# A change to a kernel

A Trainium2 kernel in Tile. Each change is traced through the code before it is run; then its result is given, and at the end why.

## The reference

~~~python
import jax, jax.numpy as jnp
from jax import lax
import numpy as np
D_MODEL = 1024
BATCH = 1
SEQ = 2048
DEPTH = 1
HEAD_DIM = 64
MIX_WIDTH = D_MODEL
FOX_HEADS = (MIX_WIDTH // 2) // HEAD_DIM
SWA_Q_HEADS = (MIX_WIDTH // 2) // HEAD_DIM
SWA_KV_HEADS = 2
SWA_GROUP = SWA_Q_HEADS // SWA_KV_HEADS
WINDOW = 128
Q_BLOCK = 128
ROPE_THETA = 10000.0
RMS_EPS = 1e-6
FOX_W = FOX_HEADS * HEAD_DIM
SWA_W = SWA_Q_HEADS * HEAD_DIM
SWA_KV_W = SWA_KV_HEADS * HEAD_DIM
IN_SIZES = (FOX_W, FOX_W, FOX_W, FOX_HEADS, FOX_W, SWA_W, SWA_KV_W, SWA_KV_W, SWA_W)
IN_WIDTH = FOX_W * 4 + FOX_HEADS + SWA_W * 2 + SWA_KV_W * 2
kernel_name = "hybrid_fox_swa_sink_parallel_heads"
def rms_norm(x, g):
    xf = x.astype(jnp.float32)
    y = xf * lax.rsqrt(jnp.mean(xf * xf, axis=-1, keepdims=True) + RMS_EPS)
    return (y * g.astype(jnp.float32)).astype(x.dtype)
def rope(x, positions):
    half = HEAD_DIM // 2
    inv_freq = ROPE_THETA ** (-jnp.arange(half, dtype=jnp.float32) / half)
    ang = positions.astype(jnp.float32)[..., None] * inv_freq
    cos = jnp.cos(ang)[:, :, None, :]
    sin = jnp.sin(ang)[:, :, None, :]
    xf = x.astype(jnp.float32)
    x1, x2 = xf[..., :half], xf[..., half:]
    return jnp.concatenate([x1 * cos - x2 * sin, x2 * cos + x1 * sin], axis=-1).astype(x.dtype)
def forgetting_attention(q, k, v, f_logit):
    B, S, H, d = q.shape
    nb = S // Q_BLOCK
    cum = jnp.cumsum(jax.nn.log_sigmoid(f_logit.astype(jnp.float32)), axis=1)
    cum = cum.transpose(0, 2, 1)
    kh = k.transpose(0, 2, 1, 3)
    vh = v.transpose(0, 2, 1, 3)
    q_blocks = q.transpose(0, 2, 1, 3).reshape(B, H, nb, Q_BLOCK, d).transpose(2, 0, 1, 3, 4)
    c_blocks = cum.reshape(B, H, nb, Q_BLOCK).transpose(2, 0, 1, 3)
    key_pos = jnp.arange(S)
    scale = d ** -0.5
    def one_block(args):
        qb, cb, n = args
        s = jnp.einsum('bhqd,bhkd->bhqk', qb, kh, preferred_element_type=jnp.float32) * scale
        s = s + cb[..., None] - cum[:, :, None, :]
        q_pos = n * Q_BLOCK + jnp.arange(Q_BLOCK)
        causal = key_pos[None, :] <= q_pos[:, None]
        s = jnp.where(causal, s, -jnp.inf)
        p = jax.nn.softmax(s, axis=-1)
        return jnp.einsum('bhqk,bhkd->bhqd', p.astype(vh.dtype), vh)
    out = lax.map(one_block, (q_blocks, c_blocks, jnp.arange(nb)))
    return out.transpose(1, 0, 3, 2, 4).reshape(B, S, H * d)
def sliding_window_sink_attention(q, k, v, sinks):
    B, S, _, d = q.shape
    nb = S // Q_BLOCK
    qb = q.reshape(B, nb, Q_BLOCK, SWA_KV_HEADS, SWA_GROUP, d)
    def with_prev(t):
        t = t.reshape(B, nb, Q_BLOCK, SWA_KV_HEADS, d)
        prev = jnp.pad(t[:, :-1], ((0, 0), (1, 0), (0, 0), (0, 0), (0, 0)))
        return jnp.concatenate([prev, t], axis=2)
    kk, vv = with_prev(k), with_prev(v)
    s = jnp.einsum('bnqhgd,bnshd->bnhgqs', qb, kk, preferred_element_type=jnp.float32) * (d ** -0.5)
    i = jnp.arange(Q_BLOCK)[:, None]
    j = jnp.arange(2 * Q_BLOCK)[None, :]
    rel = i + Q_BLOCK - j
    band = (rel >= 0) & (rel < WINDOW)
    valid_blk = (jnp.arange(nb)[:, None, None] > 0) | (j[None] >= Q_BLOCK)
    mask = band[None] & valid_blk
    s = jnp.where(mask[None, :, None, None], s, -jnp.inf)
    sink = jnp.broadcast_to(
        sinks.astype(jnp.float32).reshape(SWA_KV_HEADS, SWA_GROUP)[None, None, :, :, None, None],
        s.shape[:-1] + (1,))
    p = jax.nn.softmax(jnp.concatenate([s, sink], axis=-1), axis=-1)[..., :-1]
    out = jnp.einsum('bnhgqs,bnshd->bnqhgd', p.astype(vv.dtype), vv)
    return out.reshape(B, S, SWA_Q_HEADS * d)
def setup_inputs(seed: int = 0) -> dict:
    key = jax.random.key(seed)
    ks = jax.random.split(key, 12)
    x = jax.random.normal(ks[0], (BATCH, SEQ, D_MODEL), jnp.float32)
    c = jax.random.normal(ks[1], (BATCH, D_MODEL), jnp.float32)
    positions = jnp.broadcast_to(jnp.arange(SEQ, dtype=jnp.int32)[None, :], (BATCH, SEQ))
    w_ada = jax.random.normal(ks[2], (DEPTH, D_MODEL, 3 * D_MODEL), jnp.float32) * (0.5 * D_MODEL ** -0.5)
    b_ada = jax.random.normal(ks[3], (DEPTH, 3 * D_MODEL), jnp.float32) * 0.02
    g_pre = 1.0 + 0.1 * jax.random.normal(ks[4], (DEPTH, D_MODEL), jnp.float32)
    w_in = jax.random.normal(ks[5], (DEPTH, D_MODEL, IN_WIDTH), jnp.float32) * D_MODEL ** -0.5
    b_fgate = jax.random.uniform(ks[6], (DEPTH, FOX_HEADS), jnp.float32, 1.0, 4.0)
    sinks = jax.random.normal(ks[7], (DEPTH, SWA_Q_HEADS), jnp.float32)
    w_out = jax.random.normal(ks[8], (DEPTH, MIX_WIDTH, D_MODEL), jnp.float32) * MIX_WIDTH ** -0.5
    g_post = 1.0 + 0.1 * jax.random.normal(ks[9], (DEPTH, D_MODEL), jnp.float32)
    return {"x": x, "c": c, "positions": positions, "w_ada": w_ada, "b_ada": b_ada,
            "g_pre": g_pre, "w_in": w_in, "b_fgate": b_fgate, "sinks": sinks,
            "w_out": w_out, "g_post": g_post}
def reference(x, c, positions, w_ada, b_ada, g_pre, w_in, b_fgate, sinks, w_out, g_post):
    B, S, _ = x.shape
    split_points = [int(v) for v in np.cumsum(IN_SIZES)[:-1]]
    for l in range(DEPTH):
        mod = jax.nn.silu(c) @ w_ada[l] + b_ada[l]
        shift, scale, gate = jnp.split(mod, 3, axis=-1)
        h = rms_norm(x, g_pre[l]) * (1.0 + scale[:, None, :]) + shift[:, None, :]
        proj = h @ w_in[l]
        qa, ka, va, fa, za, qb, kb, vb, zb = jnp.split(proj, split_points, axis=-1)
        oa = forgetting_attention(
            qa.reshape(B, S, FOX_HEADS, HEAD_DIM),
            ka.reshape(B, S, FOX_HEADS, HEAD_DIM),
            va.reshape(B, S, FOX_HEADS, HEAD_DIM),
            fa + b_fgate[l])
        oa = oa * jax.nn.silu(za)
        qb = rope(qb.reshape(B, S, SWA_Q_HEADS, HEAD_DIM), positions)
        kb = rope(kb.reshape(B, S, SWA_KV_HEADS, HEAD_DIM), positions)
        ob = sliding_window_sink_attention(qb, kb, vb.reshape(B, S, SWA_KV_HEADS, HEAD_DIM), sinks[l])
        ob = ob * jax.nn.silu(zb)
        y = jnp.concatenate([oa, ob], axis=-1) @ w_out[l]
        x = x + gate[:, None, :] * rms_norm(y, g_post[l])
    return x
_drawn_inputs = setup_inputs
def setup_inputs(seed=0):
    import zlib
    import numpy as np
    out = dict(_drawn_inputs(seed))
    spreads = {}
    factors = {'sinks': 8.0}
    for name, (base, spread) in spreads.items():
        noise = np.random.default_rng([zlib.crc32(name.encode()), seed]).standard_normal(out[name].shape)
        drawn = base * np.exp(spread * noise) if base else spread * noise
        out[name] = __import__('jax').numpy.asarray(drawn.astype(out[name].dtype))
    for name, factor in factors.items():
        out[name] = (out[name] * factor).astype(out[name].dtype)
    return out
~~~

## The kernel

This version passes the check below. Parts that the changes do not touch are left out, as marked.

~~~python
import math
from contextlib import ExitStack
import concourse.bass as bass
import concourse.tile as tile
from concourse import mybir
from concourse.bass_isa import ReduceOp
# ... lines 7 to 13 stand in the diff
AF = mybir.ActivationFunctionType
ALU = mybir.AluOpType
AX = mybir.AxisListType
P = 128
S = 2048
D = 1024
KT = D // P
NB = S // P
CH = 512
# ... lines 23 to 27 left out
VB = P + 8
# ... lines 29 to 52 left out
):
    nc = tc.nc
    V, A, G, PE, SP = nc.vector, nc.scalar, nc.gpsimd, nc.tensor, nc.sync
    xs, os_ = x[0], out[0]
    w_ada0, w_in0, w_out0 = w_ada[0], w_in[0], w_out[0]
# ... lines 58 to 61 left out
    ps_bk = bkx.enter_context(tc.tile_pool(name="ps_bk", bufs=1, space=PSUM, reuse_waits="tile"))
    psx = ExitStack()
    ps_x = psx.enter_context(tc.tile_pool(name="ps_x", bufs=5, space=PSUM, reuse_waits="tile"))
    const = ctx.enter_context(tc.tile_pool(name="const", bufs=1))
    small = ctx.enter_context(tc.tile_pool(name="small", bufs=4))
    o_d = [dram.tile([CH, D], F32, name=f"o_d{t}") for t in range(NCH)]
    z_d = dram.tile([KT, P, S], F32, name="z_d")
    mx_d = [dram.tile([P, 1], F32, name=f"mx_d{n}") for n in range(3)]
    def sm(n, tag):
        return small.tile([P, n], F32, tag=tag, name=tag)
    def pow2_floor(dst, src, bits_tag):
        t = sm(1, bits_tag)
        V.tensor_scalar(t[:], src, 1.0e-30, None, op0=ALU.max)
        V.tensor_scalar(dst.bitcast(I32), t[:].bitcast(I32), 0x7F800000, None, op0=ALU.bitwise_and)
    def rsqrt_mean(dst, ss, n):
        v = sm(n, "rs_v")
        V.tensor_scalar(v[:], ss, 1.0 / D, EPS, op0=ALU.mult, op1=ALU.add)
        y = sm(n, "rs_y")
# ... lines 80 to 93 stand in the diff
    wpool = right.enter_context(tc.tile_pool(name="wpool", bufs=2, side="right"))
    wpq = right.enter_context(tc.tile_pool(name="wpq", bufs=1, side="right"))
    mxp = right.enter_context(tc.tile_pool(name="mxp", bufs=3, side="right"))
    early = ExitStack()
    def early_pool(name, bufs):
        return early.enter_context(tc.tile_pool(name=name, bufs=bufs, side="right", reuse_waits="tile"))
    xin, hst, vbw = early_pool("xin", 4), early_pool("hst", 3), early_pool("vbw", 1)
    trig = early_pool("trig", 1)
    swx = ExitStack()
    swc = swx.enter_context(tc.tile_pool(name="swc", bufs=1))
    hT = [hpool.tile([P, 2, KT, CH], F16, name=f"hT{i}") for i in range(NCH)]
    cosT = swc.tile([P, S], F32, name="cosT")
    sinT = swc.tile([P, S], F32, name="sinT")
    pH = const.tile([P, 1], F32, name="pH")
    Gp = const.tile([P, KT], F32, name="Gp")
    Shp = const.tile([P, KT], F32, name="Shp")
    ident = const.tile([P, P], F32, name="ident")
    identb = const.tile([P, P], BF16, name="identb")
    identh = const.tile([P, P], F16, name="identh")
    dmaskT = const.tile([P, P], BF16, name="dmaskT")
    lift = const.tile([P, 1], F32, name="lift")
    pfl = const.tile([P, 1], F32, name="pfl")
    csum = const.tile([P, 8, NB], F32, name="csum")
    dmask = const.tile([P, P], BF16, name="dmask")
    triu = const.tile([P, P], F32, name="triu")
    ones = const.tile([P, P], F32, name="ones")
    sil = const.tile([P, KT], F32, name="sil")
    kf = const.tile([P, 1], F32, name="kf")
    mxs = const.tile([P, 3], F32, name="mxs")
# ... lines 123 to 128 stand in the diff
        return kap
    bk = [ps_bk.tile([P, CH], F32, name=f"bk{n}") for n in range(3)]
    held, order_ = set(), [0, 1, 2]
    def bank(hold=False):
        n = next(n for n in order_ if n not in held)
        order_.remove(n)
        order_.append(n)
        if hold:
            held.add(n)
        return n
    def release(n):
        held.discard(n)
        order_.remove(n)
        order_.append(n)
    late = []
    def after(n, f):
        late.append([n, f])
# ... lines 146 to 152 left out
    first = ("kb", "vb", "zb0")
    def w_load(key, pieces):
        width = VB if key == "vb" else P
        raw = (vbw if key == "vb" else wpool).tile([P, KT, width], F32, tag="wraw", name=f"wr_{key}")
        o = 0
        for col0, n in pieces:
            G.dma_start(raw[:, :, o:o + n], w_in0[:, col0:col0 + n].rearrange("(k p) n -> p k n", p=P))
            o += n
        wq[key] = [raw]
    def w_max(key):
        mx = sm(1, "w_mx")
        V.tensor_reduce(mx[:], wq[key][0][:], axis=AX.XY, op=ALU.max, apply_absolute_value=True)
        md = mx_d[len(kaps_seen) % 3]
        kaps_seen.append(key)
        G.dma_start(md[:], mx[:])
        wq[key].append(md)
    def w_back(key):
        mxr = mxp.tile([P, P], F32, tag="mxr", name="mxr")
        G.dma_start(mxr[:], wq[key].pop().rearrange("p o -> (p o)").partition_broadcast(P))
        wq[key].append(mxr)
    def w_scale(key):
        floor = key[:2] == "qk"
        raw, mxr = wq[key]
        if key in first:
            mx2 = mxr
        else:
            mx2 = sm(1, "w_mx2")
            V.tensor_reduce(mx2[:], mxr[:], axis=AX.X, op=ALU.max)
        pw = sm(1, "w_pw")
        pow2_floor(pw[:], mx2[:], "w_p2")
        if floor:
            V.tensor_tensor(pw[:], pw[:], pfl[:], op=ALU.max)
        sw = sm(1, "w_sw")
        V.reciprocal(sw[:], pw[:])
        V.tensor_scalar(sw[:], sw[:], 2.0 ** 14, None, op0=ALU.mult)
        wq[key] = [raw, pw, sw]
    def w_high(key):
        raw, pw, sw = wq[key]
        width = VB if key == "vb" else P
        pool = vbw if key == "vb" else wpq if key[0] in "qk" else wpool
        whl = pool.tile([P, 2, KT, width], F16, tag="whl", name=f"wh_{key}")
        A.activation(whl[:, 0], raw[:], AF.Identity, scale=sw[:])
        wq[key].append(whl)
    def w_low(key, part, parts=2):
        raw, pw, sw, whl = wq[key]
        ks = slice(KT * part // parts, KT * (part + 1) // parts)
        V.scalar_tensor_tensor(whl[:, 1, ks], raw[:, ks], sw[:], whl[:, 0, ks], op0=ALU.mult, op1=ALU.subtract)
        if part == parts - 1:
            wq[key] = whl
            pws[key] = pw
    def w_split(key):
        w_scale(key)
# ... lines 205 to 211 stand in the diff
        kind, j = key[:2], key[2:]
        pw = pws[key]
        if kind == "qk":
            kap = kappa(pw, key)
            scl[key] = col(f"scl_{key}")
            V.tensor_scalar(scl[key][:], kap[:], kap[:], 0.125, op0=ALU.mult, op1=ALU.mult)
            isc[key] = col(f"isc_{key}")
            V.reciprocal(isc[key][:], scl[key][:])
        elif kind == "qb":
            kap = kappa(pw, key)
            scl[key] = col(f"scl_{key}")
            V.tensor_scalar(scl[key][:], kap[:], kaps["kb"][:], 0.125, op0=ALU.mult, op1=ALU.mult)
        elif kind == "va":
            kaps[key] = kappa(pw, key)
# ... lines 226 to 233 stand in the diff
            return [(OFF_VB, P), (OFF_FA, 8)]
        if kind == "qk":
            return [(OFF_QA + j * 64, 64), (OFF_KA + j * 64, 64)]
        return [({"qb": OFF_QB, "kb": OFF_KB, "va": OFF_VA, "za": OFF_ZA, "zb": OFF_ZB}[kind] + j * P, P)]
    def proj_units(key, ci, evac):
        st_ = {}
        def unit(k):
            if k == 0:
                st_[0] = bank(True)
            whl, ps = wq[key], bk[st_[0]][:]
            for n, (a, b) in enumerate(((0, 0), (0, 1), (1, 0))):
                PE.matmul(ps, whl[:, a, k, :], hT[ci][:, b, k, :],
                          start=(k == 0 and n == 0), stop=(k == KT - 1 and n == 2))
            if k == KT - 1:
                evac(ps, lambda: release(st_[0]))
        return [lambda k=k: unit(k) for k in range(KT)]
    def value_units(key, ci, dst):
        st_ = {}
        def unit(n_):
            if n_ == 0:
                st_[0] = bank(True)
            whl, ps = wq[key], bk[st_[0]][:]
            u = n_ // 2
            for k in range(4 * (n_ % 2), 4 * (n_ % 2) + 4):
                for n, (a, b) in enumerate(((0, 0), (1, 0), (0, 1))):
                    PE.matmul(ps[:, u * P:(u + 1) * P], hT[ci][:, a, k, u * P:(u + 1) * P], whl[:, b, k, :],
                              start=(k == 0 and n == 0), stop=(k == KT - 1 and n == 2))
            if n_ == 7:
                hi, lo = dst()
                pv4 = ps.rearrange("p (t h d) -> p t h d", t=4, h=2)
                after(1, lambda: A.activation(hi, pv4, AF.Copy, scale=PS_SCALE))
                def low():
                    for h in range(2):
                        V.scalar_tensor_tensor(lo[:, :, h], pv4[:, :, h], PS_SCALE, hi[:, :, h],
                                               op0=ALU.mult, op1=ALU.subtract)
                    release(st_[0])
                after(2, low)
        return [lambda n=n: unit(n) for n in range(8)]
    def evac_z(kt, key, ci):
        def evac(ps, free):
# ... lines 274 to 278 left out
            after(1, lambda: A.activation(t[:], ps, AF.Tanh, scale=czs[key][:]))
            after(2, mul)
        return evac
    xt, rstd, xlate = {}, {}, {}
    def load_x(t):
        if t // 4 == 1:
            xt[t] = hT[3][:, (t % 4) // 2, 4 * (t % 2):4 * (t % 2) + 4, :].rearrange("p k n -> p (k n)").bitcast(F32)
        else:
            xt[t] = (xlate["pool"] if t >= 12 else xin).tile([P, D], F32, tag="xt", name=f"xt{t}")[:]
        SP.dma_start(xt[t], xs[t * P:(t + 1) * P, :])
    def squares(ci, us=range(4)):
        if ci not in rstd:
            rstd[ci] = sm(4, "ss"), sm(4, "rst")
        for u in us:
            junk = hst.tile([P, D], BF16, tag="junk", name="junk", bufs=1)
            A.activation(junk[:], xt[ci * 4 + u], AF.Square, accum_out=rstd[ci][0][:, u:u + 1])
    def root(ci):
        ss, rst = rstd[ci]
        rsqrt_mean(rst, ss[:], 4)
    def normal(ci, us=range(4)):
        for u in us:
            t, r = ci * 4 + u, rstd[ci][1][:, u:u + 1]
            if ci == 0 or (ci == 1 and u % 2):
                A.activation(xt[t], xt[t], AF.Copy, scale=r)
            else:
                V.tensor_scalar(xt[t], xt[t], r, None, op0=ALU.mult)
    def turn(ci, k):
        px = ps_x.tile([P, CH], F32, tag="x", name="px")
        for u in range(4):
            PE.transpose(px[:, u * P:(u + 1) * P], xt[ci * 4 + u][:, k * P:(k + 1) * P], ident[:])
        hf = hst.tile([P, CH], F32, tag="hf", name="hf")
        hi, lo = hT[ci][:, 0, k, :], hT[ci][:, 1, k, :]
        def scaled():
            for dst in ([hi] if k % 2 == 0 else []) + [hf[:]]:
                A.activation(dst, px[:], AF.Identity, scale=Gp[:, k:k + 1], bias=Shp[:, k:k + 1])
        def split():
            if k % 2:
                V.tensor_copy(hi, hf[:])
            V.tensor_tensor(lo, hf[:], hi, op=ALU.subtract)
        return scaled, split
    def turn_x(ci, k):
        scaled, split = turn(ci, k)
        after(1, scaled)
        after(2, split)
    def spread(g):
        gr, gc = slice(32 * g, 32 * g + 32), slice(g * CH, (g + 1) * CH)
        for r in range(4):
            rr = slice(32 * r, 32 * r + 32)
            SP.dma_start(cosT[rr, gc], cs_[gr, :])
            SP.dma_start(sinT[rr, gc], (sp_ if r % 2 else sn_)[gr, :])
    start = ExitStack()
    st = start.enter_context(tc.tile_pool(name="start", bufs=1, reuse_waits="tile"))
    wad = start.enter_context(tc.tile_pool(name="wad", bufs=8, reuse_waits="tile"))
    with tc.manual_schedule():
        rows = st.tile([P, P], F32, name="rows")
        posi = st.tile([P, CH], I32, name="posi")
        ifr = st.tile([P, 1], F32, name="ifr")
        V.memset(rows[:], 0.0)
        V.memset(ones[:], 1.0)
        V.memset(lift[:], LIFT_A)
        SP.dma_start(rows[0:8], c[0].rearrange("(k p) -> k p", p=P))
        SP.dma_start(rows[8:16], g_pre[0].rearrange("(k p) -> k p", p=P))
        SP.dma_start(rows[16:40], b_ada[0].rearrange("(k p) -> k p", p=P))
        wa = {}
        def load_ada(half, k):
            wa[half, k] = wad.tile([P, D], F32, tag="wa", name=f"wa{half}{k}")
            SP.dma_start(wa[half, k][:], w_ada0[k * P:(k + 1) * P, half * D:(half + 1) * D])
        for k in range(1):
            load_ada(1, k)
        for g in range(4):
            SP.dma_start(posi[32 * g:32 * g + 32, :], positions[0, g * CH:(g + 1) * CH].partition_broadcast(32))
        SP.dma_start(ifr[:], inv_freq)
        for k in range(1, KT):
            load_ada(1, k)
        make_identity(nc, ident)
        for key in first:
# ... lines 355 to 357 left out
        V.tensor_copy(identb[:], ident[:])
        V.tensor_copy(identh[:], ident[:])
        PE.transpose(bk[0][:, :P], rows[:], ident[:])
        cols = st.tile([P, 40], F32, name="cols")
        V.tensor_copy(cols[:], bk[0][:, :40])
        th = st.tile([P, KT], F32, name="th")
        A.activation(th[:], cols[:, 0:8], AF.Tanh, scale=0.5)
        hc = st.tile([P, KT], F32, name="hc")
        V.tensor_scalar(hc[:], cols[:, 0:8], 0.5, None, op0=ALU.mult)
        V.scalar_tensor_tensor(sil[:], th[:], 1.0, hc[:], op0=ALU.add, op1=ALU.mult)
        silb = st.tile([P, KT, P], F32, name="silb")
        V.tensor_copy(silb[:], sil[:].unsqueeze(2).broadcast_to([P, KT, P]))
        pm = {1: [ps_x.tile([P, CH], F32, tag="x", name="pm") for _ in range(2)], 0: [bk[1], bk[2]]}
        acc = [st.tile([P, D], F32, name=f"acc{n}") for n in range(2)]
        def ada_mm(half, lhsT, rows_, begin, end):
            for n in range(2):
                PE.matmul(pm[half][n][:], lhsT, rows_[:, n * CH:(n + 1) * CH], start=begin, stop=end)
# ... lines 375 to 382 left out
        def ada_sum(half, end):
            ada_mm(half, ones[:], acc[half], False, end)
        def ada_col(half, dst):
            for n in range(2):
                dg = acc[half][:, n * CH:(n + 1) * CH].rearrange("p (k n) -> p k n", k=4)
                V.tensor_tensor(dg, pm[half][n][:].rearrange("p (k n) -> p k n", k=4),
                                ident[:].unsqueeze(1).broadcast_to([P, 4, P]), op=ALU.mult)
# ... lines 390 to 412 left out
        for _ in range(3):
# ... lines 414 to 449 left out
        for n, key in enumerate(first):
# ... lines 451 to 472 left out
        for n, key in enumerate(first):
# ... lines 474 to 520 left out
        for key in ("kb", "vb"):
            kaps[key] = kappa(pws[key], key)
        V.tensor_scalar(kf[:], kaps["vb"][:], PS_SCALE, None, op0=ALU.mult)
# ... lines 524 to 546 left out
    def swa_pool(name, bufs, **kw):
        return swa.enter_context(tc.tile_pool(name=name, bufs=bufs, reuse_waits="tile", **kw))
# ... lines 549 to 558 left out
    vb = kvp.tile([P, NB, 2, P], F16, name="vb")
# ... lines 560 to 590 left out
    def vb_units(ci):
        st_ = {}
        def unit(n_):
# ... lines 594 to 596 left out
            whl, o = wq["vb"], (u % 2) * VB
# ... lines 598 to 649 left out
    class Window:
# ... lines 651 to 664 left out
        def maxima(self):
# ... lines 666 to 668 left out
            self.sm_ = sws.tile([P, 2, 2 * P + 1], F32, tag="ss", name="sm_")
            G.tensor_copy(self.sm_[:, :, w:w + 1], snk2.unsqueeze(2))
            m = sm(2, "b_m")
            for h in range(2):
                V.tensor_tensor_reduce(self.sm_[:, h, :w], self.pss[:, h, :w], bmask[:, moff:], scale=scl[key][:],
                                       scalar=snk2[:, h:h + 1], op0=ALU.add, op1=ALU.max, accum_out=m[:, h:h + 1])
            self.nb = sm(2, "b_nb")
            V.tensor_scalar(self.nb[:], m[:], -1.0, LIFT, op0=ALU.mult, op1=ALU.add)
        def exps(self):
            w, nb_ = self.w, self.nb
            self.rs = sm(2, "b_rs")
            for h in range(2):
                A.activation(self.sm_[:, h, :w + 1], self.sm_[:, h, :w + 1], AF.Exp, bias=nb_[:, h:h + 1],
                             accum_out=self.rs[:, h:h + 1])
        def turn(self):
            nk = self.nk
            px = ps_t.tile([P, 4, P], F32, tag="t", name="pxb")
            for h in range(2):
                for b in range(nk):
                    PE.transpose(px[:, h * nk + b, :], self.sm_[:, h, b * P:(b + 1) * P], ident[:])
            self.ptt = ptp.tile([P, 8, P], F16, tag="pt", name="ptb")
            hi, lo = self.ptt[:, 0:2 * nk, :], self.ptt[:, 2 * nk:4 * nk, :]
            def low():
                V.tensor_tensor(lo, px[:, 0:2 * nk, :], hi, op=ALU.subtract)
                self.rinv = sm(2, "b_ri")
                V.reciprocal(self.rinv[:], self.rs[:])
            after(2, lambda: A.activation(hi, px[:, 0:2 * nk, :], AF.Copy))
            after(3, low)
        def pv(self):
            nk, j, i = self.nk, self.j, self.i
            po = ps_pv.tile([P, 2, 64], F32, tag="pv", name="pob")
            for h in range(2):
                for b in range(nk):
                    for n, (pp_, vv) in enumerate(((0, 0), (0, 1), (1, 0))):
                        PE.matmul(po[:, h, :], self.ptt[:, (pp_ * 2 + h) * nk + b, :],
                                  vb[:, self.k0 + b, self.g, 64 * vv:64 * vv + 64],
# ... lines 705 to 710 left out
            after(1, out_)
    pkeys, punits = [], []
    def add(key, us):
        if key not in pkeys and key not in ("kb", "vb"):
            at = len(punits) - (24 if key[:2] == "za" else 0)
            for n, (lead, f) in enumerate(((42, lambda: w_load(key, pieces(key))), (31, lambda: w_max(key)),
# ... lines 717 to 719 left out
                if key != "zb0" or lead <= 12:
                    events.setdefault(max(at - lead, n), []).append(f)
        if key not in pkeys:
            pkeys.append(key)
# ... lines 724 to 726 left out
    for kind, j in (("zb", 0), ("zb", 1), ("va", 0), ("zb", 2), ("zb", 3), ("va", 1), ("va", 2)):
        key = f"{kind}{j}"
        others += [(key, va_units(j, ci) if kind == "va" else proj_units(key, ci, evac_z(4 + j, key, ci)))
                   for ci in range(NCH)]
    def at_slice(n, f):
        events.setdefault(n, []).append(f)
    for ci in range(NCH):
        n0 = len(punits)
        add("kb", kb_units(ci))
        add("vb", vb_units(ci))
        if ci < 3:
            add(*others[ci])
            mine, punits[n0:] = punits[n0:], []
            for n, u in enumerate(mine):
                punits.append(u)
                if n % 2 == 0 and n >= 8:
                    punits.append(lambda ci=ci, k=n // 2 - 4: turn_x(ci + 1, k))
# ... lines 744 to 761 left out
    for n, (key, us) in enumerate(qbs):
# ... lines 763 to 770 left out
    def evac_qk(hd, ci):
        cols_ = slice(ci * CH, (ci + 1) * CH)
        def evac(ps, free):
            T = Ts[hd % 2]
            stg = stp.tile([P, 2, CH], F16, tag="st", name="stq")
            def lo():
                V.scalar_tensor_tensor(stg[:, 1, :], ps, PS_SCALE, stg[:, 0, :], op0=ALU.mult, op1=ALU.subtract)
                free()
                for n in range(2):
                    SP.dma_start(T[0:64, n, cols_], stg[0:64, 0, :])
                SP.dma_start(T[64:128, 3, cols_], stg[64:128, 0, :])
                SP.dma_start(T[0:64, 2:4, cols_], stg[64:128, :, :])
                SP.dma_start(T[64:128, 1, cols_], stg[0:64, 1, :])
            after(1, lambda: A.activation(stg[:, 0, :], ps, AF.Copy, scale=PS_SCALE))
            after(2, lo)
# ... lines 786 to 788 left out
    def za_units(hd, n):
        j, ci = hd // 2, 2 * (hd % 2) + n
        return proj_units(f"za{j}", ci, evac_z(j, f"za{j}", ci))
# ... lines 792 to 797 left out
    for hd in range(1, 9):
        for part in range(6):
            if part in (3, 5):
                add(f"za{(hd - 1) // 2}", za_units(hd - 1, (part - 3) // 2))
            elif hd < 8:
                add(f"qk{hd}", qk_units(hd, (0, 1, 2, 0, 3)[part]))
    windows = [Window(j, i) for j in range(4) for i in range(NB)]
    pos = [0]
    def fill(n, each=None):
        for _ in range(n):
# ... lines 808 to 817 left out
            tick()
    swa_order = tc.manual_schedule()
    with swa_order:
        fill(N_PRO - 4, tick2)
        psx.close()
        sws = swa_pool("sws", 2)
        ptp = swa_pool("ptp", 3)
# ... lines 825 to 830 stand in the diff
        windows[0].maxima()
        fill(2, tick2)
        windows[0].exps()
        fill(2, tick2)
        for n, wd in enumerate(windows):
            goal = base + (N_SWA - base) * (n + 1) // NW
            todo = goal - pos[0]
            if n:
                windows[n - 1].turn()
            tick()
            if n:
                wd.exps()
            fill(todo // 2)
            if n + 1 < NW:
                windows[n + 1].scores()
            tick()
            if n + 1 < NW:
                windows[n + 1].maxima()
# ... lines 849 to 854 stand in the diff
        windows[NW - 2].pv()
        tick()
        fill(5)
        tick()
        fill(6)
# ... lines 860 to 865 stand in the diff
    def fox_pool(name, bufs, **kw):
        return fox.enter_context(tc.tile_pool(name=name, bufs=bufs, reuse_waits="tile", **kw))
    ps_st = fox_pool("ps_st", 2, space=PSUM)
    ps_po = fox_pool("ps_po", 1, space=PSUM)
    foxl, foxo = ExitStack(), ExitStack()
    op_ = foxl.enter_context(tc.tile_pool(name="opa", bufs=2, reuse_waits="tile"))
    stp = foxl.enter_context(tc.tile_pool(name="stpa", bufs=3, reuse_waits="tile"))
# ... lines 873 to 877 left out
    gacc = gat.tile([P, D], F32, name="gacc")
    gw = {}
    def gate_load(k):
        gw[k] = gat.tile([P, D], F32, tag="gw", name=f"gw{k}")
        src = {KT: b_ada[0, 2 * D:3 * D].partition_broadcast(P), KT + 1: g_post[0].partition_broadcast(P)}
        G.dma_start(gw[k][:], src[k] if k in src else w_ada0[k * P:(k + 1) * P, 2 * D:3 * D])
    def gate_use(k):
        if k == 0:
            V.tensor_scalar(gacc[:], gw[k][:], sil[:, 0:1], None, op0=ALU.mult)
        elif k < KT:
            V.scalar_tensor_tensor(gacc[:], gw[k][:], sil[:, k:k + 1], gacc[:], op0=ALU.mult, op1=ALU.add)
        elif k == KT:
            for n in range(2):
                cc = slice(n * CH, (n + 1) * CH)
                pg = bk[bank()][:]
                PE.matmul(pg, ones[:], gacc[:, cc], start=True, stop=True)
                V.tensor_tensor(gw[k][:, cc], pg, gw[k][:, cc], op=ALU.add)
# ... lines 895 to 897 left out
    def ext_rows(src, dst):
        px = bk[bank()][:]
        for u in range(4):
            PE.matmul(px[0:XR, u * P:(u + 1) * P], src[:, u, :], identh[:], start=True, stop=True)
        after(1, lambda: A.activation(dst, px[64:XR, :], AF.Copy))
    vt, lk, lq = fx["vt"], fx["lk"], fx["lq"]
    Ts = [fxq.tile([P, 4, S], F16, name=f"T{n}") for n in range(2)]
    def key_limbs(hd):
        cv = sm(NB, "a_cv")
        V.tensor_scalar(cv[:], csum[:, hd, :], isc[f"qk{hd}"][:], None, op0=ALU.mult)
        for col, x_, nx in ((64, XA, True), (65, XB, True), (68, XC, False)):
            V.tensor_scalar(lk[:, :, col], cv[:], 1.0 / x_, None, op0=ALU.mult)
            if nx:
                cv2 = sm(NB, "a_cv")
                V.scalar_tensor_tensor(cv2[:], lk[:, :, col], -x_, cv[:], op0=ALU.mult, op1=ALU.add)
# ... lines 913 to 916 left out
    def max_units(hd, ci):
        T = Ts[hd % 2]
        def seg(u, pc):
            if (u, pc) == (0, 0):
                mxt[hd, ci] = sm(16, "a_m")
# ... lines 922 to 924 left out
            mx = bk[bank()][:]
            PE.matmul(mx[:, :w], T[0:XM, 0, i * P:(i + 1) * P], T[0:XM, 2, pc * CH:pc * CH + w],
                      start=True, stop=pc < ci)
            if pc == ci:
                PE.matmul(mx[:, w - P:w], identb[:], dmask[:], start=False, stop=True)
            V.tensor_reduce(m3[:, u, pc:pc + 1], mx[:, :w], axis=AX.X, op=ALU.max)
        def rows():
            m3 = mxt.pop((hd, ci))[:].rearrange("p (u c) -> p u c", u=4)
            if ci:
                m4 = sm(4, "a_m4")
                V.tensor_reduce(m4[:], m3[:, :, 0:ci + 1], axis=AX.X, op=ALU.max)
# ... lines 936 to 940 left out
            mr = sm(4, "a_mr")
# ... lines 942 to 948 left out
    class Step:
        def __init__(self, hd, ci, blocks, first, last):
            self.hd, self.ci, self.first, self.last = hd, ci, first, last
            self.blocks, o = [], 0
            for b in blocks:
                u0 = max(0, b - 4 * ci)
                self.blocks.append((b, u0, o))
                o += CH - u0 * P
            self.w = o
        def scores(self):
            T, ci = Ts[self.hd % 2], self.ci
            self.st = ps_st.tile([P, 2 * CH], F32, tag="st", name="sta")
            for b, u0, o in self.blocks:
                w = CH - u0 * P
                kb_ = slice(b * P, (b + 1) * P)
                qc = slice(ci * CH + u0 * P, (ci + 1) * CH)
                diag = b >= 4 * ci
                PE.matmul(self.st[:, o:o + w], T[:, 3, kb_], T[:, 1, qc], start=True, stop=False)
                PE.matmul(self.st[:, o:o + w], T[0:XR, 2, kb_], T[0:XR, 0, qc], start=False, stop=not diag)
                if diag:
                    PE.matmul(self.st[:, o:o + P], identb[:], dmaskT[:], start=False, stop=True)
        def exp32(self):
            self.p32 = fxp.tile([P, 2 * CH], F32, tag="p32", name="p32")
            A.activation(self.p32[:, :self.w], self.st[:, :self.w], AF.Exp, scale=scl[f"qk{self.hd}"][:], bias=lift[:])
        def exp16(self):
            self.ph = fxh.tile([P, 2, 2 * CH], F16, tag="ph", name="pha")
            A.activation(self.ph[:, 0, :self.w], self.st[:, :self.w], AF.Exp, scale=scl[f"qk{self.hd}"][:], bias=lift[:])
        def low(self):
            V.tensor_tensor(self.ph[:, 1, :self.w], self.p32[:, :self.w], self.ph[:, 0, :self.w], op=ALU.subtract)
        def pv(self):
# ... lines 979 to 982 left out
            for n, (b, u0, o) in enumerate(self.blocks):
                for u in range(u0, 4):
                    pq = slice(o + (u - u0) * P, o + (u - u0 + 1) * P)
                    PE.matmul(po[:, u, :], ph[:, 0, pq], vt[:, b, hd, 0:65],
                              start=(self.first and n == 0 and u == 0), stop=False)
                    PE.matmul(po[:, u, 0:64], ph[:, 0, pq], vt[:, b, hd, 65:VW], start=False, stop=False)
                    PE.matmul(po[:, u, :], ph[:, 1, pq], vt[:, b, hd, 0:65], start=False,
                              stop=(self.last and n == len(self.blocks) - 1))
            if self.last:
                rinv = sm(4, "a_ri")
                V.reciprocal(rinv[:], po[:, :, 64])
                on = op_.tile([P, 4, 64], F32, tag="ona", name="ona")
                V.tensor_tensor(on[:], po[:, :, 0:64], rinv[:].unsqueeze(2).broadcast_to([P, 4, 64]), op=ALU.mult)
                SP.dma_start(o_d[self.ci][:, hd * 64:(hd + 1) * 64].rearrange("(u p) d -> p u d", p=P), on[:])
        po_ = {}
    steps = []
    for hd in range(8):
# ... lines 1000 to 1002 left out
    NS = len(steps) // 8
    munits, ext = [], None
    for hd in range(8):
# ... lines 1006 to 1009 left out
    munits.append(ext)
    M_HEAD, M_LEAD, PV_LAG = 44, 26, 2
    def w_slot(n):
        return oio["w"][:, n // KT, n % KT, :]
    def open_out():
        nonlocal op_, stp
        foxl.close()
        hpx.close()
# ... lines 1018 to 1024 stand in the diff
        w_raw[m] = stp.tile([P, CH], F32, tag="st", name=f"wo{m}")
# ... lines 1026 to 1035 stand in the diff
            self.t = t
        def load(self):
            t = self.t
            rows_ = slice(t * P, (t + 1) * P)
            self.o = Ts[0][:, t % 2, :].bitcast(F32)
# ... lines 1041 to 1057 stand in the diff
                self.b = bank(True)
                if n == 0:
                    self.ss = sm(2, "y_ss")
                else:
                    self.x = oio["x"]()
# ... lines 1063 to 1069 stand in the diff
            def evac():
                if n == 0:
                    self.y = oio["y"]()
                junk = stp.tile([P, 2, CH], BF16, tag="st", name="yj")
                A.activation(junk[:, 0, :], py, AF.Square, accum_out=self.ss[:, n:n + 1])
                V.tensor_tensor(self.y[:, cc], py, gacc[:, cc], op=ALU.mult)
                release(b)
            after(1, evac)
            if n == 1:
# ... lines 1079 to 1087 stand in the diff
    ounits = []
# ... lines 1089 to 1103 stand in the diff
            opos[0] += 1
            if each:
                each()
    with tc.manual_schedule():
        mi = 0
        for n in range(2):
            for c_ in range(NCH):
                ext_rows(lq[0], Ts[n][64:XR, 0, c_ * CH:(c_ + 1) * CH])
# ... lines 1112 to 1124 left out
        for _ in range(3):
            tick()
        steps[0].scores()
        p0, p_tot = pos[0], len(punits) - pos[0]
        w_all = sum(s.w for s in steps[:7 * NS])
        w_acc = 0
        for s, stp_ in enumerate(steps):
            hd, r = divmod(s, NS)
            w_acc += stp_.w
            npn = p0 + min(p_tot, 14 + p_tot * w_acc // w_all) - pos[0]
            fil = fill
            if hd == 7 and r >= 8:
                npn, fil = N_IN * (r - 7) // (NS - 8) - opos[0], ofill
            m_goal = min(len(munits), M_LEAD + int(round((s + 1) * M_HEAD / NS)))
            todo = []
            nmn = m_goal - mi
            a = b = 0
            while a < npn or b < nmn:
                if b >= nmn or (a < npn and a * nmn <= b * npn):
                    todo.append(lambda: fil(1))
                    a += 1
                else:
                    todo.append(munits[mi + b])
                    b += 1
# ... lines 1149 to 1165 left out
                u()
            if 3 <= r < 7 and hd + 1 < 8:
                key_rows(hd + 1, r - 3)
            if hd == 7 and r == 0:
                open_out()
            if hd == 7 and 1 <= r <= 8:
                w_out_split(2 * r - 2)
                w_out_split(2 * r - 1)
# ... lines 1174 to 1184 stand in the diff
                gate_use(s // 8)
        assert pos[0] == len(punits) and mi == len(munits) and opos[0] == N_IN and not events
        tick()
        steps[-1].low()
        for n in range(PV_LAG, 0, -1):
            steps[-n].pv()
        tick()
        tick()
        fxs.close()
        oiop = fox_pool("oio", 2, side="right")
        oio["x"] = lambda: oiop.tile([P, D], F32, tag="xr", name="xr")
        oio["y"] = lambda: oiop.tile([P, D], F32, tag="yg", name="yg")
        ofill(len(ounits) - opos[0], tick2)
        for _ in range(4):
# ... lines 1199 to 1204 left out
_OUTS = [((1, S, D), "float32")]
def kernel(**inputs):
# ... lines 1207 to 1213 left out
    for name in _INS:
        a = _np.ascontiguousarray(inputs[name])
        arrays[f"in_{name}_dram"] = a
        args.append(nc.dram_tensor(f"in_{name}_dram", a.shape, _mybir.dt.from_np(a.dtype), kind="ExternalInput").ap())
    freq = _np.array([[10000.0 ** (-(j % 32) / 32.0)] for j in range(P)], _np.float32)
    arrays["in_freq_dram"] = freq
    args.append(nc.dram_tensor("in_freq_dram", freq.shape, _mybir.dt.from_np(freq.dtype), kind="ExternalInput").ap())
    for i, (shape, dtype) in enumerate(_OUTS):
        dt = _mybir.dt.from_np(_np.dtype(dtype))
        args.append(nc.dram_tensor(f"out_{i}_dram", shape, dt, kind="ExternalOutput").ap())
# ... lines 1224 to 1227 left out
~~~

## The check

Each version is built for the chip and then run in the instruction-level simulator with its race detector on. The run must end, and the outputs must be finite and agree with the reference within bounds. A version can fail by a data race, a semaphore race, a deadlock, NaN or inf, wrong values, a read of memory that it has not written, or a refusal by the build. The simulator fills memory that was never written with NaN and refuses most reads of bytes that still belong to an earlier tile. Tile gives a tile its slot at its first write; tiles of one tag take their slots in the order in which the code first writes them, while other ready work may be reordered; a deadlock over slots is found when the kernel is built.

## Change 1, to the kernel above

~~~diff
--- before.py
+++ after.py
@@ -7,7 +7,6 @@
 from concourse.masks import make_identity
 from concourse._compat import with_exitstack
 F32 = mybir.dt.float32
-F32R = mybir.dt.float32r
 F16 = mybir.dt.float16
 BF16 = mybir.dt.bfloat16
 I32 = mybir.dt.int32
@@ -80,14 +79,21 @@
         h = small.tile([P, n], I32, tag="rs_h", name="rs_h")
         V.tensor_scalar(h[:], v[:].bitcast(I32), 1, None, op0=ALU.logical_shift_right)
         V.tensor_scalar(y[:].bitcast(I32), h[:], -1, 0x5F3759DF, op0=ALU.mult, op1=ALU.add)
+        V.tensor_scalar(v[:], v[:], -0.5, None, op0=ALU.mult)
         for it in range(3):
             t = sm(n, "rs_t")
-            V.tensor_tensor(t[:], y[:], y[:], op=ALU.mult)
-            V.tensor_tensor(t[:], t[:], v[:], op=ALU.mult)
-            V.tensor_scalar(t[:], t[:], -0.5, 1.5, op0=ALU.mult, op1=ALU.add)
+            if n == 1:
+                V.scalar_tensor_tensor(t[:], y[:], y[:], v[:], op0=ALU.mult, op1=ALU.mult)
+            else:
+                V.tensor_tensor(t[:], y[:], y[:], op=ALU.mult)
+                V.tensor_tensor(t[:], t[:], v[:], op=ALU.mult)
             y2 = dst if it == 2 else sm(n, "rs_y")
-            V.tensor_tensor(y2[:], y[:], t[:], op=ALU.mult)
+            V.scalar_tensor_tensor(y2[:], t[:], 1.5, y[:], op0=ALU.add, op1=ALU.mult)
             y = y2
+    def root_scale(dst, ss):
+        h = small.tile([P, 1], I32, tag="rs_h", name="sc_h")
+        V.tensor_scalar(h[:], ss.bitcast(I32), 1, None, op0=ALU.logical_shift_right)
+        V.tensor_scalar(dst.bitcast(I32), h[:], -1, 0x5F3759DF + (15 << 23), op0=ALU.mult, op1=ALU.add)
     right = ExitStack()
     hpx = ExitStack()
     hpool = hpx.enter_context(tc.tile_pool(name="hpool", bufs=1))
@@ -123,6 +129,10 @@
     bmask = const.tile([P, 2 * P], F32, name="bmask")
     bfg = const.tile([P, 8], F32, name="bfg")
     snk = const.tile([P, 8], F32, name="snk")
+    fac8 = const.tile([P, KT], F32, name="fac8")
+    wrt = const.tile([P, 1], F32, name="wrt")
+    wsc = const.tile([P, KT], F32, name="wsc")
+    ysc = const.tile([P, 1], F32, name="ysc")
     def kappa(pw, name):
         kap = const.tile([P, 1], F32, name=f"kap_{name}")
         V.tensor_scalar(kap[:], pw[:], pH[:], 0.125, op0=ALU.mult, op1=ALU.mult)
@@ -205,7 +215,7 @@
         w_high(key)
         w_low(key, 0, 1)
     pws = {}
-    scl, isc, czs, facs, kaps = {}, {}, {}, {}, {}
+    scl, isc, czs, kaps = {}, {}, {}, {}
     def col(name):
         return const.tile([P, 1], F32, name=name)
     def w_done(key):
@@ -226,8 +236,8 @@
         else:
             czs[key] = col(f"cz_{key}")
             V.tensor_scalar(czs[key][:], pw[:], pH[:], 2.0 ** -29, op0=ALU.mult, op1=ALU.mult)
-            facs[key] = col(f"fac_{key}")
-            V.tensor_tensor(facs[key][:], kaps["vb" if kind == "zb" else f"va{j}"][:], czs[key][:], op=ALU.mult)
+            n = int(j) + (4 if kind == "zb" else 0)
+            V.tensor_tensor(fac8[:, n:n + 1], kaps["vb" if kind == "zb" else f"va{j}"][:], czs[key][:], op=ALU.mult)
     def pieces(key):
         kind, j = key[:2], int(key[2:] or 0)
         if kind == "vb":
@@ -825,6 +835,10 @@
         ps_s = swa_pool("ps_s", 1, space=PSUM)
         ps_t = swa_pool("ps_t", 2, space=PSUM)
         ps_pv = swa_pool("ps_pv", 1, space=PSUM)
+        wsp = swa_pool("wsp", 2)
+        wss = swa_pool("wss", 1).tile([P, 16], F32, name="wss")
+        wst = sm(4, "wst")
+        wsq = {}
         base = N_PRO
         NW = len(windows)
         windows[0].scores()
@@ -849,6 +863,12 @@
             fill(todo - todo // 2)
             if n >= 2:
                 windows[n - 2].pv()
+            if n:
+                A.activation(wsq[n - 1][:], wsq[n - 1][:], AF.Square, accum_out=wss[:, (n - 1) % 16:(n - 1) % 16 + 1])
+            if n and n % 16 == 0:
+                V.tensor_reduce(wst[:, n // 16 - 1:n // 16], wss[:], axis=AX.X, op=ALU.add)
+            wsq[n] = wsp.tile([P, P], F32, tag="wsq", name="wsq")
+            SP.dma_start(wsq[n][:], w_out0[n // 8 * P:(n // 8 + 1) * P, n % 8 * P:(n % 8 + 1) * P])
         windows[NW - 1].turn()
         tick()
         fill(5)
@@ -860,6 +880,13 @@
         windows[NW - 1].pv()
         tick()
         tick()
+        A.activation(wsq[NW - 1][:], wsq[NW - 1][:], AF.Square, accum_out=wss[:, 15:16])
+        V.tensor_reduce(wst[:, 3:4], wss[:], axis=AX.X, op=ALU.add)
+        wsum = sm(1, "w_mx2")
+        V.tensor_reduce(wsum[:], wst[:], axis=AX.X, op=ALU.add)
+        pw_ = bk[bank()][:, 0:1]
+        PE.matmul(pw_, ones[:], wsum[:], start=True, stop=True)
+        root_scale(wrt[:], pw_)
     swa.close()
     swx.close()
     fox = ExitStack()
@@ -1018,7 +1045,12 @@
         wo = foxo.enter_context(tc.tile_pool(name="wo", bufs=1, reuse_waits="tile"))
         op_ = foxo.enter_context(tc.tile_pool(name="opo", bufs=2, reuse_waits="tile"))
         stp = foxo.enter_context(tc.tile_pool(name="stpo", bufs=3, reuse_waits="tile"))
-        oio["w"] = wo.tile([P, 2, KT, D], F32R, name="wohl")
+        oio["w"] = wo.tile([P, 2, KT, D], F16, name="wohl")
+        fm = sm(1, "w_p2")
+        V.tensor_reduce(fm[:], fac8[:], axis=AX.X, op=ALU.max)
+        V.reciprocal(fm[:], fm[:])
+        V.tensor_tensor(ysc[:], wrt[:], fm[:], op=ALU.mult)
+        V.tensor_scalar(wsc[:], fac8[:], ysc[:], None, op0=ALU.mult)
     w_raw = {}
     def w_out_load(m):
         k, cc = m // 2, slice((m % 2) * CH, (m % 2 + 1) * CH)
@@ -1026,10 +1058,9 @@
         SP.dma_start(w_raw[m][:], w_out0[k * P:(k + 1) * P, cc])
     def w_out_split(m):
         k, cc = m // 2, slice((m % 2) * CH, (m % 2 + 1) * CH)
-        fac = facs[f"za{k}" if k < 4 else f"zb{k - 4}"]
         raw, hi = w_raw.pop(m), w_slot(k)[:, cc]
-        A.activation(hi, raw[:], AF.Copy, scale=fac[:])
-        V.scalar_tensor_tensor(w_slot(8 + k)[:, cc], raw[:], fac[:], hi.bitcast(F32), op0=ALU.mult, op1=ALU.subtract)
+        A.activation(hi, raw[:], AF.Copy, scale=wsc[:, k:k + 1])
+        V.scalar_tensor_tensor(w_slot(8 + k)[:, cc], raw[:], wsc[:, k:k + 1], hi, op0=ALU.mult, op1=ALU.subtract)
     oio = {}
     class Out:
         def __init__(self, t):
@@ -1041,17 +1072,30 @@
             SP.dma_start(self.o, o_d[t // 4][(t % 4) * P:(t % 4 + 1) * P, :])
             self.z = Ts[0][:, 2 + t % 2, :].bitcast(F32).rearrange("p (k n) -> p k n", k=KT)
             SP.dma_start(self.z, z_d[:, :, rows_].rearrange("k p n -> p k n"))
-        def turn(self, h):
-            px = bk[bank()][:].rearrange("p (k n) -> p k n", k=4)
-            ks = slice(4 * h, 4 * h + 4)
-            for k in range(4):
-                PE.transpose(px[:, k, :], self.o[:, (4 * h + k) * P:(4 * h + k + 1) * P], ident[:])
-            if h == 0:
-                self.hl = [wpool.tile([P, KT, P], F32R, tag=tag, name=f"oz_{tag}") for tag in ("wraw", "whl")]
-            hi, lo = self.hl[0][:, ks, :], self.hl[1][:, ks, :]
-            after(1, lambda: V.tensor_tensor(self.z[:, ks, :], px, self.z[:, ks, :], op=ALU.mult))
-            after(2, lambda: A.activation(hi, self.z[:, ks, :], AF.Copy))
-            after(3, lambda: V.tensor_tensor(lo, self.z[:, ks, :], hi.bitcast(F32), op=ALU.subtract))
+        def turn(self):
+            px = [bk[bank()][:].rearrange("p (k n) -> p k n", k=4) for _ in range(2)]
+            for k in range(KT):
+                PE.transpose(px[k // 4][:, k % 4, :], self.o[:, k * P:(k + 1) * P], ident[:])
+            self.hl = wpool.tile([P, 2, KT, P], F16, tag="whl", name="oz")
+            self.sc = sm(1, "w_pw")
+            hi, lo = self.hl[:, 0], self.hl[:, 1]
+            gs = sm(1, "w_mx")
+            def gate():
+                for h in range(2):
+                    z = self.z[:, 4 * h:4 * h + 4, :]
+                    V.tensor_tensor(z, px[h], z, op=ALU.mult)
+            def squares_():
+                junk = wpool.tile([P, KT, P], BF16, tag="wraw", name="zj")
+                A.activation(junk[:], self.z, AF.Square, accum_out=gs[:])
+            def scale_():
+                pg = bk[bank()][:, 0:1]
+                PE.matmul(pg, ones[:], gs[:], start=True, stop=True)
+                root_scale(self.sc[:], pg)
+            after(1, gate)
+            after(2, squares_)
+            after(4, scale_)
+            after(5, lambda: A.activation(hi, self.z, AF.Copy, scale=self.sc[:]))
+            after(6, lambda: V.scalar_tensor_tensor(lo, self.z, self.sc[:], hi, op0=ALU.mult, op1=ALU.subtract))
         def product(self, n, k):
             cc = slice(n * CH, (n + 1) * CH)
             if k == 0:
@@ -1063,7 +1107,7 @@
                     SP.dma_start(self.x[:], xs[self.t * P:(self.t + 1) * P, :])
             py, b = bk[self.b][:], self.b
             for m_, (i, j) in enumerate(((0, 0), (0, 1), (1, 0))):
-                PE.matmul(py, self.hl[i][:, k, :], w_slot(8 * j + k)[:, cc],
+                PE.matmul(py, self.hl[:, i, k, :], w_slot(8 * j + k)[:, cc],
                           start=(k == 0 and m_ == 0), stop=(k == KT - 1 and m_ == 2))
             if k < KT - 1:
                 return
@@ -1079,9 +1123,14 @@
                 after(3, self.store)
         def store(self):
             ss, y = self.ss, self.y
+            inv = sm(1, "w_sw")
+            V.tensor_tensor(inv[:], self.sc[:], ysc[:], op=ALU.mult)
+            V.reciprocal(inv[:], inv[:])
             V.tensor_tensor(ss[:, 0:1], ss[:, 0:1], ss[:, 1:2], op=ALU.add)
+            V.tensor_scalar(ss[:, 0:1], ss[:, 0:1], inv[:], inv[:], op0=ALU.mult, op1=ALU.mult)
             rst = sm(1, "y_rs")
             rsqrt_mean(rst, ss[:, 0:1], 1)
+            V.tensor_tensor(rst[:], rst[:], inv[:], op=ALU.mult)
             V.scalar_tensor_tensor(y[:], y[:], rst[:], self.x[:], op0=ALU.mult, op1=ALU.add)
             SP.dma_start(os_[self.t * P:(self.t + 1) * P, :], y[:])
     outs = [Out(t) for t in range(NB)]
@@ -1089,15 +1138,15 @@
     for t in range(NB):
         for q in range(16):
             ounits.append(lambda t=t, q=q: outs[t].product(q // 8, q % 8))
-            if t + 1 < NB and q in (4, 7):
-                ounits.append(lambda t=t, q=q: outs[t + 1].turn(int(q == 7)))
+            if t + 1 < NB and q == 2:
+                ounits.append(lambda t=t: outs[t + 1].turn())
     opos = [0]
-    N_IN = 2 * 18
+    N_IN = 2 * 17
     oio["x"] = lambda: wpq.tile([P, D], F32, tag="whl", name="xr")
     oio["y"] = lambda: gat.tile([P, D], F32, tag="gw", name="yg")
     def ofill(n, each=None):
         for _ in range(n):
-            n_, q = divmod(opos[0], 18)
+            n_, q = divmod(opos[0], 17)
             if q == 0 and n_ + 2 < NB:
                 outs[n_ + 2].load()
             ounits[opos[0]]()
@@ -1174,11 +1223,10 @@
             if hd == 7 and r < 8:
                 w_out_load(2 * r)
                 w_out_load(2 * r + 1)
-            if hd == 7 and r in (4, 5):
-                outs[r - 4].load()
-            if hd == 7 and r == 6:
-                outs[0].turn(0)
-                outs[0].turn(1)
+            if hd == 7 and r in (2, 3):
+                outs[r - 2].load()
+            if hd == 7 and r == 4:
+                outs[0].turn()
             if s % 8 == 0 and s // 8 < KT + 2:
                 gate_load(s // 8)
             if s % 8 == 6 and s // 8 < KT + 2:
~~~

### Trace

1. The diff in order.
- `F32R` is dropped.
- `rsqrt_mean` folds -0.5 into `v` and fuses two operations. `root_scale` is new, on tag `rs_h`.
- New consts are `fac8`, `wrt`, `wsc`, `ysc`. `facs` becomes columns of `fac8`.
- The SWA phase gains pools `wsp` (2) and `wss` (1), tile `wst`, 64 loads of `w_out` blocks, squares, and one matmul into a `bk` bank.
- `open_out` makes `oio["w"]` F16 and computes `ysc` and `wsc`. `w_out_split` uses `wsc`.
- `Out.turn` becomes one call with stages after 1, 2, 4, 5 and 6, on tags `whl`, `wraw`, `w_pw`, `w_mx`. `product` indexes a single tile and `store` undoes the scale.
- Units per tile go from 18 to 17, and `N_IN` to 34.
- In head 7, `outs[0]` and `outs[1]` load at r=2 and 3 instead of 4 and 5, and `turn` moves from r=6 to r=4.

2. `rsqrt_mean`: `h` reads `v` before `v` becomes -0.5v. Then t = y·y·(-0.5v) and y2 = (t+1.5)·y, the same Newton step. With n=1 the scalar operand is `y[:]`, shape [P,1], which is legal. With n=4 the two-instruction form remains.

3. `root_scale`: adding 15<<23 to the magic constant gives about 2^15/sqrt(ss), within a few percent. The source is PSUM read as int32, 4 bytes wide and aligned. VectorE may take one PSUM input and here takes one.

4. Does F16 overflow? `gs` is summed over the free dim by `accum_out` and over partitions by the ones matmul, so |z| ≤ sqrt(ss) and |hi| is at most about 2^15·1.04 = 34000, below 65504. For the weights, `wsc = fac8*wrt/max(fac8)` ≤ `wrt`, so the same bound holds. Typical `hi` for z is 2^15/362 = 90, and its low part stays well represented.

5. Weight norm loop. At n=1, `wsq[0]` is squared into column 0, then `wsq[1]` is loaded. At n=16, `wsq[15]` goes to column 15 and the reduce fills `wst` column 0. n=32 and 48 fill columns 1 and 2. After the loop `wsq[63]` fills column 15 and `wst[:, 3:4]` follows. All 16 columns are written before each reduce. Rows n//8 and columns n%8 cover the 8x8 blocks. With two `wsq` buffers, block n needs the slot of n-2, whose square is already issued. This closes.

6. `fac8`: is every column written before `open_out`? `w_all` sums `steps[:7 * NS]`, so all `punits` are issued by the end of head 6, and `w_done` for za3 with them. `open_out` runs at head 7, r=0. All eight columns exist.

7. `store`: py carries sc·ysc and inv = 1/(sc·ysc). ss is multiplied by inv twice and rst by inv once, so y·rst is correct. Two pointer scalars share fp32.

8. Banks in `turn`: at q=2 one bank is held by `product`, so the two calls of `bank()` take the other two, and `scale_` reuses one after `gate` has read it. `whl` has two slots: tile t+1 is first written five ticks after q=2 of tile t, when tile t-1 is finished. `w_pw` has four slots and about two live.

9. `outs[0].turn()` at r=4 needs six ticks before the first product at r=8. The old placement at r=6 needed three. The tick lines are partly left out, but the gap grew from two steps to four while the depth doubled. No failure can be derived here.

10. The moved loads. `load` does `SP.dma_start(self.o, o_d[t // 4][(t % 4) * P:(t % 4 + 1) * P, :])`, all 1024 columns. Who writes `o_d[0]` columns 448 to 511? Only the `self.last` branch of `Step.pv` for hd=7, ci=0, through `o_d[self.ci][:, hd * 64:(hd + 1) * 64]`.

11. How many steps does ci=0 take? Its blocks 0 to 3 have `u0` = 0, 1, 2, 3 and widths 512, 384, 256, 128, total 1280. `self.st` holds `2 * CH` = 1024 columns, so at least two steps are needed. The line building `steps` is left out, but whatever its order, the last ci=0 step has r ≥ 1.

12. When is that step's `pv` issued? The call inside the loop is left out, but the tail fixes the lag: after the loop, `for n in range(PV_LAG, 0, -1): steps[-n].pv()` with `PV_LAG` = 2 issues the last two steps. The loop therefore issues `steps[s - 2].pv()` in iteration s. The step at r=1 gets its `pv` in iteration r=3 at the earliest.

13. Against that, `if hd == 7 and r in (2, 3): outs[r - 2].load()` puts the load of `outs[0]` in iteration r=2, where at best the r=0 step has had its `pv`. In program order the read precedes the only write of columns 448:512 of `o_d[0]` rows 0 to 127. Tile derives dependencies from traced order, so the later write waits for the read, not the reverse. Before the change the load was at r=4, after r=3. `outs[1]` at r=3 depends on its place within the iteration, which does not matter further.

14. Does anything else fill those bytes? The SWA outputs are o columns 512 and up. Heads 0 to 6 write columns 0 to 447. So the DMA copies never-written DRAM into `Ts[0]`. The transpose of k=3 (columns 384 to 511) then carries it into z, into `gs`, and through the ones matmul into the scale of the whole tile.

15. Could `Ts[0]` be busy at r=2? It belongs to head 6, whose last scores are issued before head 7's loop steps, and `max_units` for head 7 uses `Ts[1]`. No second fault here.

16. Weighing: scaling, tags and banks close. The early load of `outs[0]` is certain on every schedule, since trace order itself puts it before its producer. The bytes are NaN fill, so NaN would follow downstream, but the first event is a read of memory not yet written. The forecast is failure by that read.

Verdict before the run: it reads memory that it has not written, or goes out of bounds (chance of passing: 7 in 100).

### Result

The version produced NaN or inf.

~~~text
NonfiniteError: o_d0_69 has 8192 nan elements, 6.25%
~~~

## Trying a fix

Steps 10 to 14 found this fault. A 128-row load of `o_d0` takes 131072 elements; columns 448:512 are 8192, the stated 6.25%. The repair must load after head 7's `pv` write; restoring only the load's iterations does that and leaves `turn` its lead.

~~~diff
--- before.py
+++ after.py
@@ -1224,6 +1224,6 @@
                 w_out_load(2 * r)
                 w_out_load(2 * r + 1)
-            if hd == 7 and r in (2, 3):
-                outs[r - 2].load()
+            if hd == 7 and r in (4, 5):
+                outs[r - 4].load()
             if hd == 7 and r == 4:
                 outs[0].turn()
~~~

Iterations 4 and 5 loaded `outs[0]` and `outs[1]` correctly before the change, so the head 7 columns are written first. In iteration 4 the load still precedes `outs[0].turn()` in code order, and Tile makes the transposes wait. The six-tick chain keeps its start. Risks are later faults that the NaN hid: tick counts on left-out lines, banks without a hold, and the new F16 scaling. Passing is likely. Chance of passing: 80 in 100.

The patched version passed the check.

The run confirms that loading `outs[0]` and `outs[1]` in iterations 4 and 5 cures the fault, and that `turn` can stay at r=4 with its six-tick chain; the patched version was not run on a chip. The patch gives up the two-iteration earlier start of both loads and keeps the rest of the change. Whether `outs[1]` needed to move from r=3 was not tested alone, and no other printed place needs mending.

## Why change 1 failed

The deciding rule is read after write in program order: Tile makes a read wait only for writes traced before it, so a load traced ahead of the store takes whatever the DRAM tile holds. Before the change the loads at r=4 and 5 stood after iteration 3 and were protected by that order. A chip would be harmed too: it would read whatever DRAM held instead of head 7's output (not run).

The trace in hindsight. The forecast was right that the version fails and right about the load at fault, but it named the wrong kind of failure: it expected a read of unwritten memory, and the run was reported as NaN or inf. Steps 10 to 13 decided it, and they hold.

Step 16 is false in how the failure would show: it set the NaN downstream and forecast "failure by that read", while the check reported the NaN in the `o_d0_69` operand itself.

Step 12 inferred the place of `pv` from the tail because the call in the loop is left out, and the result agrees with it. Step 14's "The SWA outputs are o columns 512 and up" rested on left-out lines; the count of 8192 NaN elements, which equals 64 columns of 128 rows, supports it. Step 9's doubt about ticks was not settled by the failing run; the patched version keeps `turn` at r=4 and passed, so the lead is enough there.

To carry over. When a load of a scratch DRAM tile is moved earlier in a software-pipelined loop, find the iteration in which the last writer of each column range is issued, lag included, and check that the load still comes after it in code order.
